# A change to a kernel

A Trainium2 kernel in raw Bass. Each change is traced through the code before it is run; then its result is given, and at the end why.

## The inputs

From the reference program:

~~~python
D_MODEL = 1024
BATCH = 1
SEQ = 256
DEPTH = 2
CTX_LEN = 256
GRID_W = 64
ROPE_BASE = 10000.0
NORM_EPS = 1e-6
LN_EPS = 1e-5
NEG_INF = -1e30
N_MOD = 9
FFN_RES = 0.5
D_FF = 2816
A_HEADS = 8
A_KV_HEADS = 2
A_HEAD_DIM = 64
A_WINDOW = 128
A_BLOCK = 128
B_CH = 512
B_KERNEL = 31
A_Q_W = A_HEADS * A_HEAD_DIM
A_KV_W = A_KV_HEADS * A_HEAD_DIM
AB_IN_W = A_Q_W + 2 * A_KV_W + 2 * B_CH
AB_OUT_W = A_Q_W + B_CH
C_HEADS = 8
C_Q_LORA = 256
C_KV_LORA = 256
C_NOPE = 128
C_ROPE = 64
C_V = 128
C_BLOCK = 128
kernel_name = "hybrid_prefix_dit_macaron_block"
_drawn_inputs = setup_inputs
def setup_inputs(seed: int = 0) -> dict:
    key = jax.random.key(seed)
    ks = jax.random.split(key, 32)
    f32 = jnp.float32
    n_even = (DEPTH + 1) // 2
    n_odd = DEPTH // 2
    def w(k, shape, fan_in, gain=1.0):
        return jax.random.normal(k, shape, f32) * (gain * fan_in ** -0.5)
    def ones_noise(k, shape):
        return 1.0 + 0.02 * jax.random.normal(k, shape, f32)
    def small(k, shape):
        return 0.02 * jax.random.normal(k, shape, f32)
    return {
        "x": jax.random.normal(ks[0], (BATCH, SEQ, D_MODEL), f32),
        "c": jax.random.normal(ks[1], (BATCH, D_MODEL), f32),
        "ctx": jax.random.normal(ks[2], (BATCH, CTX_LEN, D_MODEL), f32),
        "c_ctx": jax.random.normal(ks[3], (D_MODEL,), f32),
        "w_mod": w(ks[4], (DEPTH, D_MODEL, N_MOD * D_MODEL), D_MODEL, 0.5),
        "b_mod": small(ks[5], (DEPTH, N_MOD * D_MODEL)),
        "g_norm": ones_noise(ks[6], (DEPTH, 3, D_MODEL)),
        "ffn_w_in": w(ks[7], (DEPTH, 2, D_MODEL, 2 * D_FF), D_MODEL),
        "ffn_w_out": w(ks[8], (DEPTH, 2, D_FF, D_MODEL), D_FF),
        "ab_w_in": w(ks[9], (n_even, D_MODEL, AB_IN_W), D_MODEL),
        "a_sink": 0.5 * jax.random.normal(ks[10], (n_even, A_HEADS), f32),
        "b_w_dw": w(ks[11], (n_even, B_KERNEL, B_CH), B_KERNEL),
        "b_b_dw": small(ks[12], (n_even, B_CH)),
        "b_ln_g": ones_noise(ks[13], (n_even, B_CH)),
        "b_ln_b": small(ks[14], (n_even, B_CH)),
        "ab_w_out": w(ks[15], (n_even, AB_OUT_W, D_MODEL), AB_OUT_W),
        "c_w_dq": w(ks[16], (n_odd, D_MODEL, C_Q_LORA), D_MODEL),
        "c_g_q": ones_noise(ks[17], (n_odd, C_Q_LORA)),
        "c_w_uq": w(ks[18], (n_odd, C_Q_LORA, C_HEADS * (C_NOPE + C_ROPE)), C_Q_LORA),
        "c_w_dkv": w(ks[19], (n_odd, D_MODEL, C_KV_LORA + C_ROPE), D_MODEL),
        "c_g_kv": ones_noise(ks[20], (n_odd, C_KV_LORA)),
        "c_w_uk": w(ks[21], (n_odd, C_KV_LORA, C_HEADS * C_NOPE), C_KV_LORA),
        "c_w_uv": w(ks[22], (n_odd, C_KV_LORA, C_HEADS * C_V), C_KV_LORA),
        "c_w_o": w(ks[23], (n_odd, C_HEADS * C_V, D_MODEL), C_HEADS * C_V),
        "g_final": ones_noise(ks[24], (D_MODEL,)),
    }
def setup_inputs(seed=0):
    import zlib
    import numpy as np
    out = dict(_drawn_inputs(seed))
    spreads = {}
    factors = {'b_mod': 2.697,
     'g_norm': 8.0,
     'a_sink': 8.0,
     'b_b_dw': 28.725,
     'b_ln_g': 37.213,
     'b_ln_b': 41.964,
     'c_g_q': 8.0,
     'c_g_kv': 22.354,
     'g_final': 23.341}
    for name, (base, spread) in spreads.items():
        noise = np.random.default_rng([zlib.crc32(name.encode()), seed]).standard_normal(out[name].shape)
        drawn = base * np.exp(spread * noise) if base else spread * noise
        out[name] = __import__('jax').numpy.asarray(drawn.astype(out[name].dtype))
    for name, factor in factors.items():
        out[name] = (out[name] * factor).astype(out[name].dtype)
    return out
~~~

## The kernel

This version passes the check below. Parts that the changes do not touch are left out, as marked.

~~~python
from contextlib import ExitStack
import numpy as np
import concourse.bass as bass
from concourse import mybir
P = 128
D = 1024
DT = D // P
LAT, CTX = 256, 256
TOK = LAT + CTX
D_FF = 2816
GROUPS = (8, 8, 6)
SLAB = 2048
HALF = SLAB // 2
# ... lines 14 to 17 left out
NOPE, ROPE, C_V, LORA = 128, 64, 128, 256
N_MOD = 9
MODT = N_MOD * DT
# ... lines 21 to 23 left out
FFN_SLABS = sum(g + 4 for g in GROUPS)
W_FFN0 = 0
W_AB = W_FFN0 + FFN_SLABS
W_FFN1 = W_AB + 8 + 4
W_FFN2 = W_FFN1 + FFN_SLABS
# ... lines 29 to 33 left out
FFN_W = (W_FFN0, W_FFN1, W_FFN2, W_FFN3)
# ... lines 35 to 37 left out
B_AB = FFN_OUTS
B_MLA = 3 * FFN_OUTS + 4
# ... lines 40 to 46 stand in the diff
NORM_BASE, CALL = {}, {}
_n = _c = 0
# ... lines 49 to 54 left out
_n = 0
# ... lines 56 to 72 left out
def build(nc, tokens, cond, gain, cond_cols, vecs, consts, wmod, wstream, out):
    F32, F32R, I32 = mybir.dt.float32, mybir.dt.float32r, mybir.dt.int32
    ALU, ACT, AX = mybir.AluOpType, mybir.ActivationFunctionType, mybir.AxisListType
    ds = bass.ds
    with ExitStack() as ctx:
        def sb(name, shape, dt=F32, where=ctx):
            return where.enter_context(nc.sbuf_tensor(name, shape, dt))
        def sem(name):
            return ctx.enter_context(nc.semaphore(name))
        xT = sb("xT", [P, DT, TOK])
        a_hi = sb("a_hi", [P, DT, TOK], F32R)
        a_lo = sb("a_lo", [P, DT, TOK], F32R)
        h_hi = sb("h_hi", [P, 8, TOK], F32R)
        h_lo = sb("h_lo", [P, 8, TOK], F32R)
        raw = sb("raw", [P, 2, SLAB])
        w_hi = sb("w_hi", [P, 2, SLAB], F32R)
        w_lo = sb("w_lo", [P, 2, SLAB], F32R)
        with ExitStack() as wide:
            spare = sb("spare", [P, 2048], where=wide)
        latent_copies = sb("latent_copies", [P, 3, TOK])
        kr_even_hi = sb("kr_even_hi", [P, TOK], F32R)
        work = sb("work", [P, 4, TOK])
        with ExitStack() as norms:
            sq = sb("sq", [P, 2, TOK], where=norms)
            ss = sb("ss", [P, 2, TOK], where=norms)
# ... lines 98 to 127 left out
        ry = sb("ry", [P, 6])
        hv = sb("hv", [P, 6])
# ... lines 130 to 135 stand in the diff
        gate_rows = sb("gate_rows", [P, D + P])
        with ExitStack() as turned:
            ab_pt = sb("ab_pt", [P, 2, 2, TOK], where=turned)
            ab_v = sb("ab_v", [P, TOK], where=turned)
        with ExitStack() as first:
# ... lines 141 to 146 left out
            keys_lo = sb("keys_lo", [P, 2, TOK], F32R, where=first)
        q_hi = sb("q_hi", [P, 7, TOK], F32R)
        q_lo = sb("q_lo", [P, 7, TOK], F32R)
# ... lines 150 to 155 stand in the diff
        high_slabs = (w_hi[:, 0], w_hi[:, 1], h_hi[:, 4:8].rearrange("p a n -> p (a n)"))
        low_slabs = (w_lo[:, 0], w_lo[:, 1], h_lo[:, 4:8].rearrange("p a n -> p (a n)"))
# ... lines 158 to 160 left out
        sil, prod = work[:, 0:2], work[:, 2:4]
# ... lines 162 to 170 left out
        ps = [ctx.enter_context(nc.psum_tensor(f"ps{i}", [P, 512], F32)) for i in range(8)]
        OUTB = 4
# ... lines 173 to 175 left out
        AB_S_BANK, AB_O_BANK, LN_BANK = (0, 1), 2, 3
        GLU_BANKS = ((4, 5), (6, 7), (4, 5), (4, 5))
# ... lines 178 to 183 stand in the diff
        in_small = sem("in_small")
        raw_loaded = [sem(f"raw_loaded{i}") for i in range(3)]
        hi_ready = sem("hi_ready")
        lo_ready = sem("lo_ready")
        slab_done = sem("slab_done")
        mod_loaded = [sem(f"mod_loaded{i}") for i in range(4)]
        mod_first = sem("mod_first")
        mod_dots = sem("mod_dots")
# ... lines 192 to 208 left out
        pair_free = sem("pair_free")
        sil_ready = sem("sil_ready")
# ... lines 211 to 217 left out
        hhi_ready = sem("hhi_ready")
        hid_ready = sem("hid_ready")
        tile0_done = sem("tile0_done")
        out_free = [sem(f"out_free{i}") for i in range(2)]
# ... lines 222 to 262 left out
        stat_ready = sem("stat_ready")
        lat_copy = sem("lat_copy")
# ... lines 265 to 270 stand in the diff
        CONV_ADDS = THIRD_ADDS + POOL_TAPS - 1
        REST_FROM = TAPS + OWN_TAPS
# ... lines 273 to 300 left out
        LAST_STEPS = [(1 + c, 2 + 2 * c, 2 + 3 * c) for c in range(2)]
# ... lines 302 to 307 stand in the diff
            return [(slice(0, P), hi[:, i])], [(slice(0, P), hi[:, i], lo[:, i])]
        AB_LOWS = (((LOW, h_hi[LOW, 4], keys_lo[LOW, 0]), (HIGH, h_lo[HIGH, 4], keys_lo[HIGH, 1])),)
        AB_LOWS += tuple(((LOW, h_hi[LOW, t], h_hi[HIGH, t]), (HIGH, h_lo[HIGH, t], h_lo[LOW, t])) for t in range(4))
        AB_PIECES = [(0, 4, (slab_done, W_AB + 1))]
# ... lines 312 to 317 left out
        MLA_BANKS = ((6,), (0, 1), (4, 5), (0, 1), (4, 5), (2, 3), (6, 7), (4, 5), (2, 3), (0, 1), (6, 7), (2, 3))
# ... lines 319 to 328 left out
        MLA_PIECES = {}
        for i, parts in enumerate(MLA_STEPS):
            for t, (kind, n) in enumerate(parts):
                bank = ps[MLA_BANKS[i][t]]
# ... lines 333 to 335 left out
                elif kind == "q" and n >= 4:
                    even, odd = q_hi[:, n], q_lo[:, n]
# ... lines 338 to 382 left out
        block = ctx.enter_context(nc.Block())
        @block.sync
        def _(sp):
# ... lines 386 to 390 left out
            def mod_tile(n, slot, wait=None):
                if wait is not None:
                    sp.wait_ge(mod_dots, wait)
                sp.dma_start(mring[:, slot], wmod[ds(n, 1)].rearrange("a p n -> p (a n)")) \
                  .then_inc(mod_loaded[slot], 16)
# ... lines 396 to 410 left out
            def plain(w0, w2):
                for w in range(w0, w2):
                    slab(w, w % 2, w - 1)
            def both(w0, n0, turns):
                with sp.Fori(0, turns) as i:
                    for j in range(2):
                        for k in range(2):
                            n = i * 4 + (n0 + 2 * j + k)
                            mod_tile(n, 2 * j + k, n - 3)
                        w = i * 2 + (w0 + j)
                        slab(w, (w0 + j) % 2, w - 1)
            both(4, MOD_FIRST + 4, MOD_STEPS // 2 - 1)
            plain(W_FFN0 + 2 + MOD_STEPS, W_FFN1 + 4)
            n0 = MOD_FIRST + 2 * MOD_STEPS
# ... lines 425 to 442 stand in the diff
                    slab(w + j, (w1 + j) % 2, w + (j - 1))
            def last_slab(r, i=0):
                sp.dma_start(raws[last_place(r)], wstream[ds(i + (W_FFN3 + r), 1)].rearrange("a p n -> p (a n)")) \
                  .then_inc(raw_loaded[last_place(r)], 16)
            sp.wait_ge(lo_ready, W_FFN3 + 1)
            last_slab(2)
            sp.dma_start(gain_row, gain.partition_broadcast(P).rearrange("p a n -> p (a n)")).then_inc(in_gain, 16)
            with sp.Fori(0, (LAST_SLABS - 3) // 6) as i:
                for j in range(6):
                    sp.wait_ge(lo_ready, i * 6 + (W_FFN3 + j + 1))
# ... lines 453 to 459 left out
        def _(pool):
# ... lines 461 to 467 left out
            def split_lo(w, slot):
                pool.wait_ge(hi_ready, w + 1)
                pool.tensor_tensor(w_lo[:, slot], raw[:, slot], w_hi[:, slot].bitcast(F32),
                                   ALU.subtract).then_inc(lo_ready, 1)
# ... lines 472 to 494 left out
            for i in range(len(AB_UNITS) + 6):
# ... lines 496 to 505 left out
                if i == 11:
                    slot = Q23 % 2
                    pool.wait_ge(query_hi, 1)
                    pool.tensor_tensor(w_lo[:, slot, SECOND_QUERY], raw[:, slot, SECOND_QUERY],
                                       w_hi[:, slot, SECOND_QUERY].bitcast(F32), ALU.subtract).then_inc(lo_ready, 1)
# ... lines 511 to 513 left out
                    add_taps(at, at + ADDS_AT[i])
                    at += ADDS_AT[i]
# ... lines 516 to 521 stand in the diff
            pool.memset(kr_odd_hi[LOW].bitcast(F32), 0.0).then_inc(kr_zeros, 1)
            pool.wait_ge(kr_zeros, 2)
            pool.wait_ge(lo_ready, W_MLA + 4)
# ... lines 525 to 527 left out
        def _(act):
            def split_hi(w, slot, base, i=None):
                value = 16 * (base // 2 + 1)
                act.wait_ge(raw_loaded[slot], value if i is None else i * 16 + value)
                act.activation(w_hi[:, slot], raw[:, slot], ACT.Copy).then_inc(hi_ready, 1)
# ... lines 533 to 571 left out
            def lat_tail(name, w, b):
                for j in range(4):
# ... lines 574 to 576 left out
                    for t in range(2):
                        act.wait_ge(out_free[t], b + j + 3)
                        square(name, 2 * j, xT[:, 2 * j + t, half(0)], sq[:, t, half(0)])
                if w + 5 < N_SLABS:
# ... lines 581 to 589 stand in the diff
                            act.activation(sil[:, (f + j) % 2, 0:nt], ps[2 * ((f + j) % 2)][:, 0:nt],
                                           ACT.Silu).then_inc(sil_ready, 1)
                            act.wait_ge(pair_free, i + (f + j + 3))
                            act.activation(h_hi[:, ds(i + j, 1), 0:nt].rearrange("p a n -> p (a n)"),
                                           prod[:, (f + j) % 2, 0:nt], ACT.Copy).then_inc(hhi_ready, 1)
                            act.wait_ge(raw_loaded[(w + j) % 2], i * 8 + 16 * ((w + j + 2) // 2 + 1))
                            act.activation(w_hi[:, (w + j) % 2], raw[:, (w + j) % 2],
                                           ACT.Copy).then_inc(hi_ready, 1)
                    w, f = w + size, f + size
# ... lines 599 to 611 stand in the diff
                    act.wait_ge(rope_full, TURNED.index((kind, n)) + 1)
                else:
# ... lines 614 to 898 left out
        def _(dve):
            count = [0]
            def link(ins):
                count[0] += 1
                ins.then_inc(chain, 1)
                dve.wait_ge(chain, count[0])
            def mod_dot(slot, value, n):
                dve.wait_ge(mod_loaded[slot], value)
                dve.wait_ge(mod_first, n + 1)
                dve.tensor_tensor_reduce(unread[:], mring[:, slot], cb[:, 0], 1.0, 0.0,
                                         ALU.mult, ALU.add, stage[:, 0, slot:slot + 1]).then_inc(mod_first, 1)
                dve.tensor_tensor_reduce(mring[:, slot], mring[:, slot], cb[:, 1], 1.0, 0.0, ALU.mult, ALU.add,
                                         stage[:, 1, slot:slot + 1]).then_inc(mod_dots, 1)
            def mod_store(n, done):
                dve.wait_ge(mod_dots, done)
                dve.tensor_copy(modc[:, :, ds(n, 4)], stage[:]).then_inc(mod_cols, 4)
                dve.wait_ge(mod_cols, done)
# ... lines 916 to 1054 left out
            def out_tiles(s, b, w, j, nt, i=None):
                k = (lambda x: x) if i is None else (lambda x: i + x)
                for t in range(2):
                    dve.wait_ge(*((slab_done, k(w + j + 1)) if t else (tile0_done, k(b + j + 1))))
                    bank = ps[OUTB + 2 * ((b + j) % 2) + t]
                    m = 2 * j + t if i is None else i * 2 + (2 * j + t)
                    for v in range(nt // LAT):
                        c = slice(v * LAT, (v + 1) * LAT)
                        if i is None:
                            x, g = xT[:, m, c], gate[:, s, v, m:m + 1]
                        else:
                            x, g = xT[:, ds(m, 1), c].rearrange("p a n -> p (a n)"), gate[:, s, v, ds(m, 1)]
                        last = dve.scalar_tensor_tensor(out=x, in0=bank[:, c], scalar=g, in1=x,
                                                        op0=ALU.mult, op1=ALU.add)
                    last.then_inc(out_free[t], 1)
            def split_lo(w, slot, i=None):
# ... lines 1071 to 1076 stand in the diff
                    dve.wait_ge(cond_ready, 2)
                sub = (0, 2, 3, 5)[s]
                w, f, b = FFN_W[s], s * FFN_STEPS, B_FFN[s]
# ... lines 1080 to 1104 stand in the diff
                        dve.wait_ge(mod_cols, n0)
# ... lines 1106 to 1111 stand in the diff
                            out_tiles(sub, b, w, j, nt, i)
                            split_lo(w + j + 2, (w + j) % 2, i)
# ... lines 1114 to 1136 left out
            def piece_low(kind, n):
                src, _, los, _ = MLA_PIECES[kind, n]
# ... lines 1139 to 1144 left out
            def dve_taps(first, last):
                for n in range(first, last):
# ... lines 1147 to 1164 left out
                    else:
                        ins = dve.scalar_tensor_tensor(out=whole if c == 1 and tap == TAPS - 1 else sums, in0=x, scalar=col,
# ... lines 1167 to 1190 left out
            def attention(units, u0, pt_hi_buf, pt_lo_buf, out_to):
                for i in range(len(units) + 6):
# ... lines 1193 to 1214 left out
                    if 5 <= i < 9:
# ... lines 1216 to 1219 left out
                        ins = dve.tensor_tensor(w_lo[:, rest % 2, part], raw[:, rest % 2, part],
# ... lines 1221 to 1473 left out
        def _(pe):
# ... lines 1475 to 1478 left out
            def weights(slot, c0, n=P):
                return w_hi[:, slot, c0:c0 + n], w_lo[:, slot, c0:c0 + n]
# ... lines 1481 to 1549 left out
                def product(t, k):
                    return passes(ps[OUTB + 2 * ((b + j) % 2) + t][:, 0:nt], *weights(slot, (t * kt + k) * P),
                                  *operand(k, slice(0, nt)), k == 0, k == kt - 1)
# ... lines 1553 to 1567 left out
            def both_tail(name, b, w, kt, operand, inputs):
# ... lines 1569 to 1589 left out
                def product(v, j, t):
                    c = half(v)
                    if v:
                        pe.wait_ge(lat_added, 4 * SPLIT.index(name) + 2 * (j - 2) + t + 1)
                    for k in range(kt):
                        last = passes(ps[OUTB + 2 * (j % 2) + t][:, c], *weights((w + j) % 2, (t * kt + k) * P),
                                      *operand(k, c), k == 0, k == kt - 1)
                    return last
                for j in range(2, 4):
                    pe.wait_ge(lo_ready, w + j + 1)
                    for t in range(2):
                        pe.wait_ge(out_free[t], b + j + 1)
                        product(0, j, t).then_inc(lat_done, 1)
                product(1, 2, 0).then_inc(tile0_done, 1)
                half_colsum(name, 0)
                product(1, 2, 1).then_inc(slab_done, 1)
# ... lines 1606 to 1638 stand in the diff
                            pe.wait_ge(hid_ready, f - size + k + 1)
                    if g == len(GROUPS) - 1:
# ... lines 1641 to 1648 left out
            def attention(units, u0, chunks, v, pt_buf, last_values, early_out):
                for i in range(len(units) + 5):
                    if i < len(units):
                        h, qts, _ = units[i]
# ... lines 1653 to 1657 left out
                        for n, (lhs, rhs) in enumerate(parts):
                            last = pe.matmul(ps[S_BANK[i % 3]][:], lhs, rhs, start=n == 0, stop=n == len(parts) - 1,
                                             skip_group_check=True)
# ... lines 1661 to 2134 left out
            pe.wait_ge(lo_ready, N_SLABS)
            for b in range(2):
                for j in range(2):
                    pe.wait_ge(hid_ready, f0 + f + j + 1)
                    for h in range(2):
                        last = row_product(f + j, r, b, h)
                        if j:
                            last.then_inc(row_done, 1)
# ... lines 2143 to 2155 stand in the diff
        slabs.append(part)
        at += size
    return slabs
# ... lines 2159 to 2163 left out
    for it in range(1, n // 2):
# ... lines 2165 to 2169 left out
def _stream(ffn_w_in, ffn_w_out, ab_w_in, w_dw, ab_w_out, c_w_dq, c_w_uq, c_w_dkv, c_w_uk, c_w_uv, c_w_o):
# ... lines 2171 to 2180 left out
    ab = [_pairs(wab, DT), taps.reshape(1, P, SLAB), _pairs(wq[:, half:], DT), _pairs(ab_w_out, DT)]
# ... lines 2182 to 2186 left out
    mla = [_pairs(c_w_dq, DT), _pairs(c_w_dkv[:, :LORA], DT),
           np.concatenate([kr, uq[:, :HALF]], axis=1)[None], uq[:, HALF:][None],
# ... lines 2189 to 2196 stand in the diff
    return a.reshape(-1, P).T
def _constants():
# ... lines 2199 to 2247 left out
~~~

## The check

Each version is built for the chip and then run in the instruction-level simulator with its race detector on. The run must end, and the outputs must be finite and agree with the reference within bounds. A version can fail by a data race, a semaphore race, a deadlock, NaN or inf, wrong values, a read of memory that it has not written, or a refusal by the build. The simulator fills memory that was never written with NaN and refuses most reads of bytes that still belong to an earlier tile. The race detector takes semaphore waits and drains, with what follows from them, as order. Queue order serves between TensorE's matmuls and transposes, except in the row-tile case below; on another engine it does not order a compute instruction's write after an earlier compute instruction's read, whatever the distance. It also counts as data races, when nothing orders them, two engines on one PSUM bank and 32-partition quadrant, reads included; two matmuls from different row tiles of one tiling mode into one bank and quadrant; and two Pool instructions in which different Q7 cores both read or both write the same 16 partitions, the cores being counted from each operand's start partition. A wait on an engine's compute instruction covers its earlier compute instructions. Most reads of SBUF or PSUM bytes last written under another tensor's name are refused, padding included.

## Change 1, to the kernel above

~~~diff
--- before.py
+++ after.py
@@ -40,7 +40,20 @@
 MOD_FIRST = 2 * DT
 WARM = 12
 MOD_STEPS = FFN_SLABS - 4
-MOD_PHASES = ((0, 1, 2, 3, 4), (0, 1, 2, 3, 4), (1,), ())
+MOD_PHASES = ((0, 1, 2, 3, 4), (0, 1, 2, 3, 4), (), ())
+LAST_MODS = 4
+FAST = ((), (), (1, 2), ())
+FAST_BASE = {}
+_n = 0
+for _s, _groups in enumerate(FAST):
+    for _g in _groups:
+        FAST_BASE[_s, _g] = _n
+        _n += GROUPS[_g]
+QUARTER = SLAB // 4
+RING = (slice(0, QUARTER), slice(QUARTER, 3 * QUARTER), slice(3 * QUARTER, 5 * QUARTER),
+        slice(5 * QUARTER, 7 * QUARTER))
+N_COMB, N_PROD = 5, 6
+T_ORDER, T_PLACE = (0, 2, 1, 3), (0, 1, 3, 2)
 NORMS = ("ffn0", "ab", "ln", "ffn1", "ffn2", "mla", "ckv", "ffn3", "final")
 NORM_TILES = {"ffn0": 2 * DT, "ab": 2 * DT, "ln": 4, "ffn1": 2 * DT, "ffn2": 2 * DT, "mla": 2 * DT, "ckv": 2}
 SPLIT = ("ab", "ffn1", "ffn2", "mla")
@@ -130,6 +143,10 @@
         hw = sb("hw", [P, 6])
         rt = sb("rt", [P, 6])
         squares = sb("squares", [P, 4])
+        with ExitStack() as fast:
+            t_hi = sb("t_hi", [P, 4, 4, LAT], F32R, where=fast)
+            t_lo = sb("t_lo", [P, 4, 4, LAT], F32R, where=fast)
+            extra = sb("extra", [P, 2, 3 * QUARTER], where=fast)
         with ExitStack() as padded:
             y_hi = sb("y_hi", [P, 2, LAT + 2 * PAD], F32R, where=padded)
             y_lo = sb("y_lo", [P, 2, LAT + 2 * PAD], F32R, where=padded)
@@ -150,6 +167,12 @@
         l_hi = sb("l_hi", [P, 3, TOK], F32R)
         l_lo = sb("l_lo", [P, 3, TOK], F32R)
         conv = spare[:].rearrange("p (c n) -> p c n", c=CT)
+        ring_hi = w_hi[:].rearrange("p a n -> p (a n)")
+        ring_lo = w_lo[:].rearrange("p a n -> p (a n)")
+        t_parts = tuple(x[:, c * 1024:(c + 1) * 1024]
+                        for x in (spare[:], work[:].rearrange("p a n -> p (a n)")) for c in range(2))
+        gate_copy1, neg_u2, neg_u3, gate2 = sq[:, 0, 0:LAT], sq[:, 0, LAT:TOK], sq[:, 1, 0:LAT], sq[:, 1, LAT:TOK]
+        up_sum = ss[:, 0]
         gate_row = gate_rows[:, 0:D]
         gain_row, result = mring[:, 0], mring[:, 1:3]
         raws = (raw[:, 0], raw[:, 1], spare[:])
@@ -178,6 +201,7 @@
         HALF_BANK = (2, 4)
         MOD_BANK = (4, 5)
         mod_rows_sb = ss[:, 1]
+        GATE1_BANK, GATE2_BANK, ODD_BANK, MID_BANK = (0, 1), 2, 3, 4
         in_tok = [sem(f"in_tok{i}") for i in range(4)]
         in_cond = sem("in_cond")
         in_rows = sem("in_rows")
@@ -265,6 +289,19 @@
         y_ready = [sem(f"y_ready{i}") for i in range(2)]
         kr_zeros = sem("kr_zeros")
         key_zeros = sem("key_zeros")
+        fast_loaded = [sem(f"fast_loaded{i}") for i in range(2)]
+        row_added = sem("row_added")
+        col_added = sem("col_added")
+        three_added = sem("three_added")
+        four_added = sem("four_added")
+        part_hi = sem("part_hi")
+        part_lo = sem("part_lo")
+        prod_done = sem("prod_done")
+        first_copied = sem("first_copied")
+        combined = sem("combined")
+        t_sum = sem("t_sum")
+        t_high = sem("t_high")
+        t_low = sem("t_low")
         stored = sem("stored")
         OWN_TAPS, PE_TAPS, POOL_TAPS = 20, 16, 5
         THIRD_ADDS = 2 * (TAPS - 1) - OWN_TAPS
@@ -302,6 +339,17 @@
         END_STEPS = [(it, 2 * it, 3 * it - 1) for it in range(1 + 2 * LAST_TURNS, LAST_PAIRS)]
         def row_bank(b, h):
             return ps[OUTB + 2 * b + h]
+        def token_part(x, b):
+            return x.rearrange("p (v b n) -> p b v n", v=2, b=2)[:, b]
+        def tile_part(x, kk, b):
+            return x[:, 4 * kk:4 * kk + 4].rearrange("p k (v b n) -> p b k v n", v=2, b=2)[:, b]
+        def part_view(x):
+            return x.rearrange("p (k v n) -> p k v n", k=4, v=2)
+        def part_source(part, p):
+            return (extra[:, p, 2 * QUARTER:3 * QUARTER], extra[:, p, 0:2 * QUARTER], raw[:, p, 0:2 * QUARTER],
+                    raw[:, p, 2 * QUARTER:SLAB])[part]
+        def value_at(i, factor, const):
+            return const if i is None else i * factor + const
         def first_sq(k):
             return (work[:, 0], work[:, 1], work[:, 2], work[:, 3], sq[:, 0], sq[:, 1], ss[:, 0], tap_buf[:])[k]
         def one_part(hi, lo, i):
@@ -425,18 +473,37 @@
             for j in range(4):
                 mod_tile(n0 + j, j, n0 + j - 3)
             both(W_FFN1 + 4, n0 + 4, MOD_STEPS // 2 - 1)
-            plain(W_FFN1 + 2 + MOD_STEPS, W_FFN2 + 2 + GROUPS[0])
+            plain(W_FFN1 + 2 + MOD_STEPS, W_FFN2 + 4)
             n0 += 2 * MOD_STEPS
             for j in range(4):
                 mod_tile(n0 + j, j, n0 + j - 3)
-            plain(W_FFN2 + 2 + GROUPS[0], W_FFN2 + 4 + GROUPS[0])
-            for j in range(2):
-                for k in range(2):
-                    n = n0 + 4 + 2 * j + k
-                    mod_tile(n, 2 * j + k, n - 3)
-                plain(W_FFN2 + 4 + GROUPS[0] + j, W_FFN2 + 5 + GROUPS[0] + j)
-            w1 = W_FFN2 + 6 + GROUPS[0]
-            assert n0 + 8 == 2 * MODT
+            both(W_FFN2 + 4, n0 + 4, 1)
+            assert n0 + 2 * LAST_MODS == 2 * MODT
+            def quarter_loads(w, p, wait):
+                def block(c):
+                    return wstream[ds(w, 1), :, c * QUARTER:(c + 1) * QUARTER].rearrange("a p n -> p (a n)")
+                sp.wait_ge(lo_ready, wait)
+                sp.dma_start(extra[:, p, 2 * QUARTER:3 * QUARTER], block(2)).then_inc(fast_loaded[p], 16)
+                sp.dma_start(extra[:, p, QUARTER:2 * QUARTER], block(3)).then_inc(fast_loaded[p], 16)
+                sp.dma_start(raw[:, p, QUARTER:2 * QUARTER], block(3)).then_inc(fast_loaded[p], 16)
+                sp.dma_start(raw[:, p].rearrange("p (a n) -> p a n", n=QUARTER)[:, 0::2],
+                             wstream[ds(w, 1), :, 0:2 * QUARTER].rearrange("a p (b n) -> p (a b) n", b=2)) \
+                  .then_inc(raw_loaded[p], 16)
+            def fast_loads(w0, size):
+                with sp.Fori(0, size - 1, 2) as i:
+                    for j in range(2):
+                        quarter_loads(i + (w0 + j), (w0 + j) % 2, i + (w0 + j - 1))
+            w1 = W_FFN2 + 6
+            for g, size in enumerate(GROUPS):
+                if g in FAST[2]:
+                    if g == FAST[2][0]:
+                        sp.wait_ge(mod_dots, 2 * MODT)
+                    fast_loads(w1, size)
+                    plain(w1 + size, w1 + size + 4)
+                    w1 += size + 4
+                else:
+                    plain(w1, W_FFN2 + size + 4)
+                    w1 = W_FFN2 + size + 4
             assert (w1 - W_FFN3) % 2 == 0
             with sp.Fori(w1, W_FFN3 + 1, 2) as w:
                 for j in range(2):
@@ -516,6 +583,25 @@
                 if i == LN_UNIT:
                     pool.wait_ge(ln_sum, 1)
                     split_lo(W_AB + 9, (W_AB + 9) % 2)
+            def weight_sums(n, w):
+                p = n % 2
+                pool.wait_ge(fast_loaded[p], 48 * (n // 2 + 1))
+                pool.wait_ge(raw_loaded[p], 16 * (w // 2 + 1))
+                pool.dma_start(extra[:, p, QUARTER:2 * QUARTER], extra[:, p, 2 * QUARTER:3 * QUARTER],
+                               accum_op=ALU.add).then_inc(col_added, 16)
+                pool.dma_start(raw[:, p, QUARTER:2 * QUARTER], raw[:, p, 0:QUARTER],
+                               accum_op=ALU.add).then_inc(row_added, 16)
+                pool.wait_ge(col_added, 16 * (n + 1))
+                pool.tensor_tensor(extra[:, p, 0:QUARTER], extra[:, p, QUARTER:2 * QUARTER], raw[:, p, 0:QUARTER],
+                                   ALU.add).then_inc(three_added, 1)
+                pool.wait_ge(three_added, n + 1)
+                pool.tensor_tensor(raw[:, p, 3 * QUARTER:SLAB], extra[:, p, 0:QUARTER],
+                                   raw[:, p, 2 * QUARTER:3 * QUARTER], ALU.add).then_inc(four_added, 1)
+            for s, groups in enumerate(FAST):
+                for g in groups:
+                    w = FFN_W[s] + sum(size + 4 for size in GROUPS[:g])
+                    for j in range(GROUPS[g]):
+                        weight_sums(FAST_BASE[s, g] + j, w + j)
             pool.wait_ge(lo_ready, W_MLA + 2)
             pool.memset(kr_even_hi[HIGH].bitcast(F32), 0.0).then_inc(kr_zeros, 1)
             pool.wait_ge(kr_zeros, 1)
@@ -581,9 +667,86 @@
                     act.wait_ge(slab_done, w + 4)
                     split_hi(w + 5, (w + 1) % 2, w + 5)
                     modulated(name, 0)
+            def part_high(part, n, w, p, i=None):
+                if part == 0:
+                    act.wait_ge(fast_loaded[p], value_at(i, 24, 48 * (n // 2 + 1)))
+                if part == 1:
+                    act.wait_ge(three_added, value_at(i, 1, n + 1))
+                if part == 2:
+                    act.wait_ge(row_added, value_at(i, 16, 16 * (n + 1)))
+                if part == 3:
+                    act.wait_ge(four_added, value_at(i, 1, n + 1))
+                act.activation(ring_hi[:, RING[part]], part_source(part, p), ACT.Copy) \
+                   .then_inc(hi_ready if part == 3 else part_hi, 1)
+            def fast_step(w, f, n, q, i=None, ahead=True):
+                p = n % 2
+                act.wait_ge(prod_done, value_at(i, N_PROD, N_PROD * n + 1))
+                act.activation(gate_copy1, ps[GATE1_BANK[p]][:, 0:LAT], ACT.Copy).then_inc(first_copied, 1)
+                if ahead:
+                    part_high(0, n + 1, w + 1, 1 - p, i)
+                    act.wait_ge(prod_done, value_at(i, N_PROD, N_PROD * n + 3))
+                    part_high(1, n + 1, w + 1, 1 - p, i)
+                    act.wait_ge(prod_done, value_at(i, N_PROD, N_PROD * n + 5))
+                    part_high(2, n + 1, w + 1, 1 - p, i)
+                else:
+                    act.wait_ge(prod_done, N_PROD * n + 4)
+                    split_hi(w + 1, (w + 1) % 2, w + 1)
+                act.wait_ge(prod_done, value_at(i, N_PROD, N_PROD * n + 6))
+                act.activation(sil[:, p, 0:LAT], ps[GATE1_BANK[p]][:, 0:LAT], ACT.Silu)
+                act.wait_ge(slab_done, value_at(i, 1, w + 1))
+                if ahead:
+                    part_high(3, n + 1, w + 1, 1 - p, i)
+                else:
+                    split_hi(w + 2, w % 2, w + 2)
+                act.wait_ge(combined, value_at(i, N_COMB, N_COMB * n + 5))
+                act.activation(sil[:, p, LAT:TOK], gate2, ACT.Silu).then_inc(sil_ready, 1)
+                act.wait_ge(pair_free, value_at(i, 1, f + 3))
+                dst = h_hi[:, q] if i is None else h_hi[:, ds(i + q, 1)].rearrange("p a n -> p (a n)")
+                act.activation(dst, prod[:, p], ACT.Copy).then_inc(hhi_ready, 1)
+            def fast_group(w, f, n, size):
+                with act.Fori(0, size - 3, 2) as i:
+                    for j in range(2):
+                        fast_step(w + j, f + j, n + j, j, i)
+                for q in (size - 2, size - 1):
+                    fast_step(w + q, f + q, n + q, q, None, q < size - 1)
+            def plain_outs(s, g, w, b):
+                if g + 1 not in FAST[s]:
+                    with act.Fori(0, 3, 2) as i:
+                        for j in range(2):
+                            act.wait_ge(slab_done, i + (w + j + 1))
+                            act.wait_ge(raw_loaded[(w + j) % 2], i * 8 + 16 * ((w + j + 2) // 2 + 1))
+                            act.activation(w_hi[:, (w + j) % 2], raw[:, (w + j) % 2],
+                                           ACT.Copy).then_inc(hi_ready, 1)
+                    return w + 4, b + 4
+                for j in range(2):
+                    act.wait_ge(slab_done, w + j + 1)
+                    split_hi(w + j + 2, (w + j) % 2, w + j + 2)
+                    if j == 1 and g + 1 == FAST[s][0]:
+                        for c in range(4):
+                            act.wait_ge(t_sum, c + 1)
+                            act.activation(t_hi[:, T_ORDER[c]].rearrange("p k n -> p (k n)"),
+                                           t_parts[T_PLACE[c]], ACT.Copy).then_inc(t_high, 1)
+                n = FAST_BASE[s, g + 1]
+                act.wait_ge(slab_done, w + 3)
+                part_high(0, n, w + 4, 0)
+                part_high(1, n, w + 4, 0)
+                act.wait_ge(slab_done, w + 4)
+                part_high(2, n, w + 4, 0)
+                part_high(3, n, w + 4, 0)
+                if g + 1 == FAST[s][0]:
+                    act.wait_ge(t_low, 4)
+                return w + 4, b + 4
             def ffn(s, nt, tail):
                 w, f, b = FFN_W[s], s * FFN_STEPS, B_FFN[s]
                 for g, size in enumerate(GROUPS):
+                    if g in FAST[s]:
+                        fast_group(w, f, FAST_BASE[s, g], size)
+                        w, f = w + size, f + size
+                        if g == len(GROUPS) - 1:
+                            tail(w, b)
+                        else:
+                            w, b = plain_outs(s, g, w, b)
+                        continue
                     with act.Fori(0, size - 1, 2) as i:
                         for j in range(2):
                             act.wait_ge(slab_done, i + (w + j + 1))
@@ -599,13 +762,7 @@
                     if g == len(GROUPS) - 1:
                         tail(w, b)
                         continue
-                    with act.Fori(0, 3, 2) as i:
-                        for j in range(2):
-                            act.wait_ge(slab_done, i + (w + j + 1))
-                            act.wait_ge(raw_loaded[(w + j) % 2], i * 8 + 16 * ((w + j + 2) // 2 + 1))
-                            act.activation(w_hi[:, (w + j) % 2], raw[:, (w + j) % 2],
-                                           ACT.Copy).then_inc(hi_ready, 1)
-                    w, b = w + 4, b + 4
+                    w, b = plain_outs(s, g, w, b)
             def piece_high(kind, n):
                 src, his, _, (s, value) = MLA_PIECES[kind, n]
                 if (kind, n) in TURNED:
@@ -1071,6 +1228,89 @@
                 dve.wait_ge(hi_ready, w + 1 if i is None else i + (w + 1))
                 dve.tensor_tensor(w_lo[:, slot], raw[:, slot], w_hi[:, slot].bitcast(F32),
                                   ALU.subtract).then_inc(lo_ready, 1)
+            def part_low(part, n, w, p, i=None):
+                if part == 3:
+                    dve.wait_ge(hi_ready, value_at(i, 1, w + 1))
+                else:
+                    dve.wait_ge(part_hi, value_at(i, 3, 3 * n + part + 1))
+                dve.tensor_tensor(ring_lo[:, RING[part]], part_source(part, p), ring_hi[:, RING[part]].bitcast(F32),
+                                  ALU.subtract).then_inc(lo_ready if part == 3 else part_lo, 1)
+            def hidden_low(f, p, q, i=None):
+                dve.wait_ge(hhi_ready, value_at(i, 1, f + 1))
+                if i is None:
+                    hi, lo = h_hi[:, q], h_lo[:, q]
+                else:
+                    hi, lo = (x[:, ds(i + q, 1)].rearrange("p a n -> p (a n)") for x in (h_hi, h_lo))
+                dve.tensor_tensor(lo, prod[:, p], hi.bitcast(F32), ALU.subtract).then_inc(hid_ready, 1)
+            def fast_step(w, f, n, q, i=None, ahead=True, behind=True):
+                p = n % 2
+                def product(k):
+                    dve.wait_ge(prod_done, value_at(i, N_PROD, N_PROD * n + k))
+                def earlier(k):
+                    dve.wait_ge(combined, value_at(i, N_COMB, N_COMB * n + k))
+                if ahead:
+                    part_low(0, n + 1, w + 1, 1 - p, i)
+                product(2)
+                dve.wait_ge(first_copied, value_at(i, 1, n + 1))
+                dve.tensor_tensor(neg_u2, ps[ODD_BANK][:, 0:LAT], gate_copy1, ALU.subtract).then_inc(combined, 1)
+                if behind:
+                    hidden_low(f - 1, 1 - p, q - 1, i)
+                product(3)
+                earlier(1)
+                dve.tensor_tensor(neg_u3, neg_u2, ps[MID_BANK][:, 0:LAT], ALU.subtract).then_inc(combined, 1)
+                if ahead:
+                    part_low(1, n + 1, w + 1, 1 - p, i)
+                product(4)
+                earlier(2)
+                dve.tensor_tensor(up_sum[:, 0:LAT], neg_u3, ps[ODD_BANK][:, 0:LAT], ALU.subtract).then_inc(combined, 1)
+                product(5)
+                dve.tensor_tensor(up_sum[:, LAT:TOK], neg_u3, ps[GATE2_BANK][:, 0:LAT],
+                                  ALU.subtract).then_inc(combined, 1)
+                if ahead:
+                    part_low(2, n + 1, w + 1, 1 - p, i)
+                else:
+                    split_lo(w + 1, (w + 1) % 2)
+                dve.wait_ge(slab_done, value_at(i, 1, w + 1))
+                dve.tensor_tensor(gate2, ps[GATE2_BANK][:, 0:LAT], neg_u2, ALU.subtract).then_inc(combined, 1)
+                if ahead:
+                    part_low(3, n + 1, w + 1, 1 - p, i)
+                dve.wait_ge(sil_ready, value_at(i, 1, f + 1))
+                earlier(4)
+                dve.tensor_tensor(prod[:, p].rearrange("p (v b n) -> p b v n", v=2, b=2),
+                                  sil[:, p].rearrange("p (b v n) -> p b v n", v=2, b=2),
+                                  up_sum.rearrange("p (b v n) -> p b v n", v=2, b=2), ALU.mult).then_inc(pair_free, 1)
+            def fast_group(w, f, n, size):
+                fast_step(w, f, n, 0, None, True, False)
+                fast_step(w + 1, f + 1, n + 1, 1)
+                with dve.Fori(0, size - 5, 2) as i:
+                    for j in range(2, 4):
+                        fast_step(w + j, f + j, n + j, j, i)
+                for q in (size - 2, size - 1):
+                    fast_step(w + q, f + q, n + q, q, None, q < size - 1)
+                hidden_low(f + size - 1, (n + size - 1) % 2, size - 1)
+                split_lo(w + size + 1, (w + size + 1) % 2)
+            def token_sums(j):
+                p0, p1, p2, p3 = (part_view(x) for x in t_parts)
+                if j == 0:
+                    for dst, kk, b in ((p0, 0, 0), (p1, 0, 1), (p3, 1, 1)):
+                        last = dve.tensor_tensor(dst, tile_part(a_hi[:].bitcast(F32), kk, b),
+                                                 tile_part(a_lo[:].bitcast(F32), kk, b), ALU.add)
+                    link(last)
+                    dve.tensor_tensor(p0, p0, p1, ALU.subtract).then_inc(t_sum, 1)
+                else:
+                    dve.tensor_tensor(p1, p3, p1, ALU.subtract).then_inc(t_sum, 1)
+                    link(dve.tensor_tensor(p2, tile_part(a_hi[:].bitcast(F32), 1, 0),
+                                           tile_part(a_lo[:].bitcast(F32), 1, 0), ALU.add))
+                    dve.tensor_tensor(p3, p3, p0, ALU.add).then_inc(t_sum, 1)
+                    dve.wait_ge(t_sum, 3)
+                    dve.tensor_tensor(p2, p3, p2, ALU.subtract).then_inc(t_sum, 1)
+            def token_lows():
+                for c in range(4):
+                    dve.wait_ge(t_high, c + 1)
+                    k = T_ORDER[c]
+                    dve.tensor_tensor(t_lo[:, k].rearrange("p k n -> p (k n)"), t_parts[T_PLACE[c]],
+                                      t_hi[:, k].rearrange("p k n -> p (k n)").bitcast(F32),
+                                      ALU.subtract).then_inc(t_low, 1)
             def ffn(s, nt, tail, n0=0, finals=()):
                 mods = MOD_PHASES[s]
                 if s == 0:
@@ -1080,25 +1320,31 @@
                 dve.wait_ge(lo_ready, w + 2)
                 phase = 0
                 for g, size in enumerate(GROUPS):
-                    with dve.Fori(0, size - 1, 2) as i:
-                        for j in range(2):
-                            slot = (f + j) % 2
-                            dve.wait_ge(sil_ready, i + (f + j + 1))
-                            dve.tensor_tensor(prod[:, slot, 0:nt], sil[:, slot, 0:nt], ps[2 * slot + 1][:, 0:nt],
-                                              ALU.mult).then_inc(pair_free, 1)
-                            if phase in mods:
-                                mod_dot(2 * j, i * 8 + 16 * (n0 // 4 + 1), i * 2 + (n0 + 2 * j))
-                            dve.wait_ge(hhi_ready, i + (f + j + 1))
-                            hi = h_hi[:, ds(i + j, 1), 0:nt].rearrange("p a n -> p (a n)").bitcast(F32)
-                            lo = h_lo[:, ds(i + j, 1), 0:nt].rearrange("p a n -> p (a n)")
-                            dve.tensor_tensor(lo, prod[:, slot, 0:nt], hi, ALU.subtract).then_inc(hid_ready, 1)
-                            split_lo(w + j + 2, (w + j) % 2, i)
-                            if phase in mods:
-                                mod_dot(2 * j + 1, i * 8 + 16 * (n0 // 4 + 1), i * 2 + (n0 + 2 * j + 1))
-                        if phase in mods:
-                            mod_store(i * 2 + n0, i * 2 + (n0 + 4))
-                    if phase in mods:
-                        n0 += 2 * size
+                    if g in FAST[s]:
+                        fast_group(w, f, FAST_BASE[s, g], size)
+                    turns = [] if g in FAST[s] else [(0, size, phase in mods)]
+                    if (s, g) == (2, 0):
+                        turns = [(0, LAST_MODS, True), (LAST_MODS, size, False)]
+                    for q0, q1, dots in turns:
+                        with dve.Fori(0, q1 - q0 - 1, 2) as i:
+                            for j in range(2):
+                                slot = (f + j) % 2
+                                dve.wait_ge(sil_ready, i + (f + q0 + j + 1))
+                                dve.tensor_tensor(prod[:, slot, 0:nt], sil[:, slot, 0:nt], ps[2 * slot + 1][:, 0:nt],
+                                                  ALU.mult).then_inc(pair_free, 1)
+                                if dots:
+                                    mod_dot(2 * j, i * 8 + 16 * (n0 // 4 + 1), i * 2 + (n0 + 2 * j))
+                                dve.wait_ge(hhi_ready, i + (f + q0 + j + 1))
+                                hi = h_hi[:, ds(i + (q0 + j), 1), 0:nt].rearrange("p a n -> p (a n)").bitcast(F32)
+                                lo = h_lo[:, ds(i + (q0 + j), 1), 0:nt].rearrange("p a n -> p (a n)")
+                                dve.tensor_tensor(lo, prod[:, slot, 0:nt], hi, ALU.subtract).then_inc(hid_ready, 1)
+                                split_lo(w + q0 + j + 2, (w + j) % 2, i)
+                                if dots:
+                                    mod_dot(2 * j + 1, i * 8 + 16 * (n0 // 4 + 1), i * 2 + (n0 + 2 * j + 1))
+                            if dots:
+                                mod_store(i * 2 + n0, i * 2 + (n0 + 4))
+                        if dots:
+                            n0 += 2 * (q1 - q0)
                     phase += 1
                     w, f = w + size, f + size
                     if g < len(finals) and finals[g]:
@@ -1106,6 +1352,25 @@
                         finalize(*finals[g])
                     if g == len(GROUPS) - 1:
                         tail(sub, w, b)
+                        continue
+                    if g + 1 in FAST[s]:
+                        first = g + 1 == FAST[s][0]
+                        for j in range(2):
+                            out_tiles(sub, b, w, j, nt)
+                            split_lo(w + j + 2, (w + j) % 2)
+                            if first:
+                                token_sums(j)
+                        n = FAST_BASE[s, g + 1]
+                        out_tiles(sub, b, w, 2, nt)
+                        if first:
+                            token_lows()
+                        part_low(0, n, w + 4, 0)
+                        part_low(1, n, w + 4, 0)
+                        out_tiles(sub, b, w, 3, nt)
+                        part_low(2, n, w + 4, 0)
+                        part_low(3, n, w + 4, 0)
+                        phase += 1
+                        w, b = w + 4, b + 4
                         continue
                     with dve.Fori(0, 3, 2) as i:
                         for j in range(2):
@@ -1606,33 +1871,77 @@
                 token_spread(CALL[name], HALF_BANK[0], 0, 2)
                 product(1, 3, 0).then_inc(tile0_done, 1)
                 product(1, 3, 1).then_inc(slab_done, 1)
+            def plain_slab(w, f, nt, i):
+                p, slot = f % 2, w % 2
+                pe.wait_ge(hi_ready, i + (w + 1))
+                pe.wait_ge(pair_free, i + (f + 1))
+                for t in range(2):
+                    bank = ps[2 * p + t][:, 0:nt]
+                    for k in range(DT):
+                        hi, _ = weights(slot, t * HALF + k * P)
+                        pe.matmul(bank, hi, a_hi[:, k, 0:nt], start=k == 0, stop=False, skip_group_check=True)
+                        pe.matmul(bank, hi, a_lo[:, k, 0:nt], start=False, stop=False, skip_group_check=True)
+                pe.wait_ge(lo_ready, i + (w + 1))
+                for t in range(2):
+                    bank = ps[2 * p + t][:, 0:nt]
+                    for k in range(DT):
+                        _, lo = weights(slot, t * HALF + k * P)
+                        last = pe.matmul(bank, lo, a_hi[:, k, 0:nt], start=False, stop=k == DT - 1,
+                                         skip_group_check=True)
+                last.then_inc(slab_done, 1)
+            def fast_slab(w, f, n, i):
+                p = n % 2
+                gate1, gate2_bank, odd, mid = (ps[c][:, 0:LAT] for c in (GATE1_BANK[p], GATE2_BANK, ODD_BANK, MID_BANK))
+                def plain_part(kk, b):
+                    return lambda x, k: token_part(x[0][:, 4 * kk + k], b)
+                def sum_part(c):
+                    return lambda x, k: x[1][:, c, k]
+                def comb(k):
+                    pe.wait_ge(combined, i * N_COMB + (N_COMB * n + k))
+                def product(r, bank, moving, start, end):
+                    ready = (0, 1, 1, 2, 2, 3, 3)[r]
+                    for high in (True, False):
+                        if r in (0, 1, 3, 5):
+                            if ready == 3:
+                                pe.wait_ge(hi_ready if high else lo_ready, i + (w + 1))
+                            else:
+                                pe.wait_ge(part_hi if high else part_lo, i * 3 + (3 * n + ready + 1))
+                        for k in range(4):
+                            c0 = r * QUARTER + k * P
+                            for x in ((a_hi, t_hi), (a_lo, t_lo)) if high else ((a_hi, t_hi),):
+                                last = pe.matmul(bank, (ring_hi if high else ring_lo)[:, c0:c0 + P], moving(x, k),
+                                                 start=start and high and k == 0 and x[0] is a_hi,
+                                                 stop=end and not high and k == 3, skip_group_check=True)
+                    last.then_inc(slab_done if r == 6 else prod_done, 1)
+                pe.wait_ge(pair_free, i + (f + 1))
+                product(0, gate1, plain_part(0, 0), True, False)
+                product(1, odd, sum_part(1), True, True)
+                product(2, mid, sum_part(2), True, True)
+                comb(1)
+                product(3, odd, sum_part(3), True, True)
+                pe.wait_ge(pair_free, i + (f + 2))
+                product(4, gate2_bank, sum_part(0), True, False)
+                pe.wait_ge(first_copied, i + (n + 1))
+                product(5, gate1, plain_part(1, 0), False, True)
+                comb(4)
+                product(6, gate2_bank, plain_part(1, 1), False, True)
             def ffn(s, name, nt, tail):
                 w, f, b = FFN_W[s], s * FFN_STEPS, B_FFN[s]
                 for g, size in enumerate(GROUPS):
                     if g == 0 and s:
                         pe.wait_ge(pair_free, f + 2)
                         head(name, w)
-                    with pe.Fori(0 if g else 2, size - 1, 2) as i:
-                        for j in range(2):
-                            p, slot = (f + j) % 2, (w + j) % 2
-                            pe.wait_ge(hi_ready, i + (w + j + 1))
-                            pe.wait_ge(pair_free, i + (f + j + 1))
-                            for t in range(2):
-                                bank = ps[2 * p + t][:, 0:nt]
-                                for k in range(DT):
-                                    hi, _ = weights(slot, t * HALF + k * P)
-                                    pe.matmul(bank, hi, a_hi[:, k, 0:nt], start=k == 0, stop=False,
-                                              skip_group_check=True)
-                                    pe.matmul(bank, hi, a_lo[:, k, 0:nt], start=False, stop=False,
-                                              skip_group_check=True)
-                            pe.wait_ge(lo_ready, i + (w + j + 1))
-                            for t in range(2):
-                                bank = ps[2 * p + t][:, 0:nt]
-                                for k in range(DT):
-                                    _, lo = weights(slot, t * HALF + k * P)
-                                    last = pe.matmul(bank, lo, a_hi[:, k, 0:nt], start=False, stop=k == DT - 1,
-                                                     skip_group_check=True)
-                            last.then_inc(slab_done, 1)
+                    if g in FAST[s]:
+                        pe.wait_ge(out_free[0], b + 1)
+                        if g == FAST[s][0]:
+                            pe.wait_ge(t_low, 4)
+                        with pe.Fori(0, size - 1, 2) as i:
+                            for j in range(2):
+                                fast_slab(w + j, f + j, FAST_BASE[s, g] + j, i)
+                    else:
+                        with pe.Fori(0 if g else 2, size - 1, 2) as i:
+                            for j in range(2):
+                                plain_slab(w + j, f + j, nt, i)
                     w, f = w + size, f + size
                     def hidden(k, f=f, size=size):
                         if k >= size - 4:
@@ -2143,13 +2452,16 @@
 def _tiles(w, rows, width):
     k, m = w.shape
     return w.reshape(rows, P, m // width, width).transpose(2, 1, 0, 3)
-def _ffn_slabs(w_in, w_out):
+def _ffn_slabs(w_in, w_out, fast=()):
     n = D_FF // P
     gate_up = _tiles(w_in, DT, P).reshape(2, n, P, HALF)
     w_out = _tiles(w_out, n, P)
     slabs, at = [], 0
-    for size in GROUPS:
-        slabs.append(gate_up[:, at:at + size].transpose(1, 2, 0, 3).reshape(size, P, SLAB))
+    for g, size in enumerate(GROUPS):
+        part = gate_up[:, at:at + size].transpose(1, 2, 0, 3).reshape(size, P, SLAB)
+        if g in fast:
+            part = part.reshape(size, P, 4, QUARTER)[:, :, (3, 1, 0, 2)].reshape(size, P, SLAB)
+        slabs.append(part)
         part = w_out[:, :, at:at + size].reshape(4, 2, P, size * P).transpose(0, 2, 1, 3).reshape(4, P, 2 * size * P)
         if part.shape[2] < SLAB:
             part = np.concatenate([part, np.zeros((4, P, SLAB - part.shape[2]), part.dtype)], axis=2)
@@ -2189,8 +2501,9 @@
            _tiles(c_w_uk, 2, P).transpose(1, 0, 2, 3).reshape(1, P, SLAB),
            c_w_uv.reshape(2, P, D).transpose(1, 0, 2).reshape(1, P, SLAB),
            _pairs(c_w_o, DT)]
-    slabs = (_ffn_slabs(ffn_w_in[0, 0], ffn_w_out[0, 0]) + ab
-             + _ffn_slabs(ffn_w_in[0, 1], ffn_w_out[0, 1]) + _ffn_slabs(ffn_w_in[1, 0], ffn_w_out[1, 0])
+    slabs = (_ffn_slabs(ffn_w_in[0, 0], ffn_w_out[0, 0], FAST[0]) + ab
+             + _ffn_slabs(ffn_w_in[0, 1], ffn_w_out[0, 1], FAST[1])
+             + _ffn_slabs(ffn_w_in[1, 0], ffn_w_out[1, 0], FAST[2])
              + mla + _last_slabs(ffn_w_in[1, 1], ffn_w_out[1, 1]))
     return np.concatenate(slabs, axis=0)
 def _columns(a):
~~~

### Trace

1. Hunks in order.
- Constants: `MOD_PHASES[2]` emptied; `FAST[2] = (1, 2)`, `FAST_BASE` 0 and 8, `QUARTER` 512, `RING`.
- Scope `fast`: `t_hi`, `t_lo`, `extra`.
- Views: `ring_hi`/`ring_lo` over `w_hi`/`w_lo`; `t_parts` over `spare`, `work`; `gate_copy1`, `neg_u2`, `neg_u3`, `gate2` in `sq`; `up_sum` in `ss[:, 0]`.
- Banks: gate1 0/1, gate2 2, odd 3, mid 4. New semaphores and view helpers.
- SP: `both(W_FFN2 + 4, ...)`, `quarter_loads`, `fast_loads`.
- Pool: `weight_sums`.
- ACT: `part_high`, `fast_step`, `plain_outs`.
- DVE: `part_low`, `fast_step`, `token_sums`, `token_lows`, split `turns`.
- PE: `fast_slab`.
- Host: quarter order `(3, 1, 0, 2)`.

2. Numbers. `FFN_SLABS` = 34, `W_AB` = 34, `W_FFN1` = 46, `W_FFN2` = 80. Group 0 holds slabs 80..87, outputs 88..91; group 1 holds 92..99, outputs 100..103; group 2 holds 104..109, outputs 110..113; `W_MLA` = 114. SP: `plain` ends at 84, `both` loads 84, 85, `plain(86, 92)`, `fast_loads(92, 8)`, `plain(100, 104)`, `fast_loads(104, 6)`, `plain(110, 114)`. Mod tiles: 16 + 60 + 60 = 136, plus 8 = 144 = `2 * MODT`; the assert holds, and DVE's `(0, LAST_MODS, True)` turn consumes tiles 136..143.

3. Space. `fast` takes 16 + 16 + 12 = 44 KiB and closes at once, so later tensors (`y_hi`, `gate_rows`, `q_hi` and on) and the left-out ones can lie on the same bytes. The total cannot be formed, as lines 98 to 127 are left out. Is `mring` under `extra`? Its declaration is left out. `sp.wait_ge(mod_dots, 2 * MODT)` guards the first `extra` load; the `t_hi` writes wait on `t_sum`, incremented by DVE after its last `mod_dot`. `sq` and `ss` sit in the closed scope `norms`; what shares their bytes is left out.

4. Does every new read have a writer under its name? `extra[:, p, 1024:1536]` and `[512:1024]` come by DMA, `[0:512]` by the `three_added` add. `raw[:, p]` quarters 0 and 2 come by the strided DMA, quarter 1 by DMA plus accumulate, quarter 3 by the `four_added` add. `t_hi` is written by ACT after `t_sum`, `t_lo` by `token_lows`. All are covered.

5. DMA semaphores. `fast_loaded[p]` gains 48 per slab; every wait is on a multiple of 48: n=0 → 48, n=2 → 96, n=13 → 336. In ACT's loop, i·24 + 48·((n+1)//2+1) with i=2, n+1=1 gives 96, slab 3's total. Loads of slab w+2 wait `lo_ready >= w+1`, from `part_low(3)` of slab w, after ACT's part 0 wait. No two fills share a count.

6. Can `row_added` be met by different DMAs? Pool in `weight_sums(n)` waits `col_added`, not `row_added`. Row DMA n+1 is issued after slab w+1 has loaded, which waits `lo_ready >= w`, that is part 3 of slab w−1 (n−1). This does not imply row DMA n is complete. For n=0 (w=92): slab 93 loads after `lo_ready >= 92`, given by `split_lo(91)`. Pool then runs: row 0, wait `col_added` 16, the two adds, waits on slab 93, row 1. No wait on `row_added` stands on Pool's path.

7. ACT's wait for it: `act.wait_ge(row_added, 16)` in `part_high(2, 0, 92, 0)`, behind `act.wait_ge(slab_done, w + 4)`, slab 91's product. Slab 93's load needs only slab 91's split, which comes before that product. So row DMAs 0 and 1 can both be issued before ACT waits for 16. The Trainium skill, "DMA: Bandwidth & Descriptors", warns that with two DMAs in flight on one semaphore, the later one's early engine completions can fill the count before the first has landed, and that one queue does not order them. The same gap recurs mid-loop: row n+1 needs only `lo_ready` of slab n−1, and ACT's wait for 16·(n+1) stands after `prod_done` 6(n−1)+5. The value 16·(n+1) can be met by a mix of rows n and n+1. `col_added` differs: `pool.wait_ge(col_added, 16 * (n + 1))` precedes the next issue.

8. Does `col_added` reaching 16 cover row 0? No: the col DMA is issued first, and the row DMA after it. The finding of step 7 stands; behind it, ACT's read of `raw[:, p, 512:1024]` is unordered with the accumulate.

9. Ring overwrite at n=0. Part 0 and 1 cover 0..1536, slot 0 (slab 90): `slab_done >= 91` closes it. Part 2 covers 1536..2560 and part 3 2560..3584, slab 91: `slab_done >= 92` closes it. In steady state part 0 follows `prod_done` 6n+1, part 1 6n+3, part 2 6n+5, part 3 `slab_done` w+1, each after the products that read it. On exit, `split_hi(w + 1)` for w=99 writes slot 0 (0..2048, r0..r3) after 6n+4; `split_hi(w + 2)` follows `slab_done`. DVE's lows follow ACT's highs by `part_hi`/`hi_ready`.

10. PSUM. Odd bank: product 1 of step n+1 must follow DVE's `up_sum` read, combined 3; `comb(4)` of step n precedes it on PE. Mid bank likewise. Product 3 waits `comb(1)`. Gate2 bank: DVE reads after product 5's increment (`product(5)` = r4 done), product 6 waits `comb(4)`, product 4 of the next step waits `pair_free >= f+2`. Gate1: product 5 waits `first_copied`; product 0 waits `pair_free` of step n−2. Each group opens with `start` on its own bank, and no other group opens in banks 0, 1, 2 while they are open. Bank 4 against `out_tiles`: `pe.wait_ge(out_free[0], b + 1)`; the offset of `out_free` is set in left-out lines.

11. Same-engine neighbours. `gate_copy1` of step n+1 follows `pair_free >= f+3` on ACT, after DVE's read. `neg_u2` of n+1 follows `product(2)`, through PE's `comb(4)` of n, but DVE's `gate2` op (combined 5) reads `neg_u2` later; `sil_ready` of step n follows ACT's wait on combined 5, and DVE waits on it. Closed. In `token_sums(1)`, `p1` is rewritten after `p0 - p1` read it: `split_lo(91)` waits `hi_ready`, but `split_hi(91)` precedes ACT's `t_sum` waits. `out_tiles(j=1)` waits only on PE. Whether any wait covers the `t_sum` 1 instruction: none is printed on DVE between them, and PE's path through `lo_ready` of slab 89 precedes it. `dve.tensor_tensor(p3, p3, p0, ...)` is covered by `link`, yet `tensor_tensor(p1, p3, p1)` stands before that link. It writes `p1` after the read in `tensor_tensor(p0, p0, p1)` with only `out_tiles` and `split_lo` between. PE's product of slab 89 may wait `out_free`, in left-out lines, but those increments come from `out_tiles` before `token_sums(0)`. This is a write after a read on DVE with no order.

12. Weighing. Two faults appear: the `row_added` overlap (semaphore race) and the `p1` write after read (data race). The `p1` pair is unordered on every schedule and falls at slab 89's output step, before ACT's `row_added` wait after slab 91. Row DMA 1 needs `lo_ready >= 92`, from `split_lo(91)`, which DVE runs just before `token_sums(1)`; its load, sums and issue take longer than the next DVE instruction. The data race in `token_sums` is expected to be reported first.

Verdict before the run: it fails with a data race (chance of passing: 10 in 100).

### Result

The version failed with a semaphore race.

~~~text
SemaphoreRace: Activation (I-1972) waits for semaphore $199 row_added >= 16, which can be met by Pool (I-730) (incremented it to 16) and also by Pool (I-738) (incremented it to 32): on hardware the wait may pass after either.
~~~

## Trying a fix

Steps 6 and 7 found this: `$199 row_added` reaching 16 by Pool I-730, or 32 by I-738, lets Activation I-1972 pass, because Pool never waits for its own row accumulate. Step 11's `p1` overwrite, a separate printed fault, is also closed by a `t_sum` wait.

~~~diff
--- before.py
+++ after.py
@@ -598,4 +598,5 @@
                 pool.tensor_tensor(raw[:, p, 3 * QUARTER:SLAB], extra[:, p, 0:QUARTER],
                                    raw[:, p, 2 * QUARTER:3 * QUARTER], ALU.add).then_inc(four_added, 1)
+                pool.wait_ge(row_added, 16 * (n + 1))
             for s, groups in enumerate(FAST):
                 for g in groups:
@@ -1299,4 +1300,5 @@
                     dve.tensor_tensor(p0, p0, p1, ALU.subtract).then_inc(t_sum, 1)
                 else:
+                    dve.wait_ge(t_sum, 1)
                     dve.tensor_tensor(p1, p3, p1, ALU.subtract).then_inc(t_sum, 1)
                     link(dve.tensor_tensor(p2, tile_part(a_hi[:].bitcast(F32), 1, 0),
~~~

Each row accumulate is now issued only after the previous one has raised `row_added` in full, so its increments follow those that Activation counted. The counts, 16 to 224, stay the same, and neither new wait depends on later work, so no deadlock arises. The `t_sum` wait orders the read of `p1` before its overwrite. The remaining risk is a fault hidden by the early stop, such as bytes shared by `fast` or `norms` with left-out tensors. Chance of passing: 72 in 100.

The patched version passed the check.

The pass confirms that Pool's wait on `row_added` closes the reported race; on a chip the patched version was not run. The wait cures the fault and gives up overlap of one slab's row accumulate with the next slab's accumulates and sums. The try calls the `p1` overwrite "a separate printed fault", but no run reported it. The `t_sum` wait was not tested alone, so its need is not proven.

## Why change 1 failed

The deciding rule is settled: an increment that a wait for at least a count did not count is safe if it is ordered after the wait, or after the increments that the wait counted. Before the repair, neither held for successive row accumulates within a group. Before the change, `row_added` did not exist and the slabs' loads counted on `raw_loaded`, one semaphore per slot. A chip would be exposed too: ACT could split `raw[:, p, QUARTER:2 * QUARTER]` before the sum lands, giving wrong weights (not run).

The trace in hindsight. Steps 6 and 7 found the cause, and their numbers recount correctly. Step 11 raised a second suspicion, and step 12 wrongly ranked it above the cause: "The data race in `token_sums` is expected to be reported first." The run reported the semaphore race instead.

The starting kernel, which passed, prints the same shape as the `p1` pair in `mod_dot`: one `tensor_tensor_reduce` reads `mring[:, slot]`, and the next rewrites it in place with no wait between. That precedent was a reason to put the `p1` pair below the `row_added` gap. The patched version adds a wait before the `p1` write, so its pass does not tell whether the pair was a fault, and it settles nothing about the chip.

To carry over. When several instructions or DMAs raise one semaphore, check for each wait for at least a count that every increment it does not count is ordered after the wait, or after the increments which it counts. Before ranking an in-place same-engine rewrite as the first race, compare it with like pairs in the passing code.
